# A change to a kernel

A Trainium2 kernel in Tile. Each change is traced through the code before it is run; then its result is given, and at the end why.

## The inputs

From the reference program:

~~~python
D_MODEL = 2048
BATCH = 1
SEQ = 256
DEPTH = 1
GRID_W = 64
CTX_LEN = 256
EPS = 1e-6
ATT_HEADS = 16
ATT_KV_HEADS = 4
ATT_GROUP = ATT_HEADS // ATT_KV_HEADS
ATT_HEAD_DIM = 128
ATT_WIDTH = ATT_HEADS * ATT_HEAD_DIM
ATT_KV_WIDTH = ATT_KV_HEADS * ATT_HEAD_DIM
WINDOW = 128
Q_BLOCK = 128
ROPE_BASE = 10000.0
HG_HEADS = 16
HG_EXPAND = 128
HG_HEAD_V = 128
HG_FDIM = HG_HEADS * HG_EXPAND
HG_VDIM = HG_HEADS * HG_HEAD_V
CHUNK = 64
LB_REST_INIT = 1.5
N_BRANCH = 2
OFF_ATT_Q = 0
OFF_ATT_K = OFF_ATT_Q + ATT_WIDTH
OFF_ATT_V = OFF_ATT_K + ATT_KV_WIDTH
OFF_ATT_G = OFF_ATT_V + ATT_KV_WIDTH
OFF_HG_Q = OFF_ATT_G + ATT_WIDTH
OFF_HG_FF = OFF_HG_Q + HG_FDIM
OFF_HG_FB = OFF_HG_FF + HG_FDIM
OFF_HG_I = OFF_HG_FB + HG_FDIM
OFF_HG_G = OFF_HG_I + HG_VDIM
OFF_MERGE = OFF_HG_G + HG_VDIM
IN_COLS = OFF_MERGE + N_BRANCH * D_MODEL
kernel_name = 'hybrid_hgrn2_swa_sink_block'
_drawn_inputs = setup_inputs
def setup_inputs(seed: int = 0) -> dict:
    key = jax.random.key(seed)
    ks = jax.random.split(key, 17)
    f32 = jnp.float32
    nrm = lambda k, shape: jax.random.normal(k, shape, dtype=f32)
    return {
        'x': nrm(ks[0], (BATCH, SEQ, D_MODEL)),
        'c': nrm(ks[1], (BATCH, D_MODEL)),
        'ctx': nrm(ks[2], (BATCH, CTX_LEN, D_MODEL)),
        'c_ctx': nrm(ks[3], (D_MODEL,)),
        'w_ada': nrm(ks[4], (DEPTH, D_MODEL, 3 * D_MODEL)) * (0.5 * D_MODEL ** -0.5),
        'b_ada': nrm(ks[5], (DEPTH, 3 * D_MODEL)) * 0.02,
        'norm_gain': 1.0 + 0.02 * nrm(ks[6], (DEPTH, D_MODEL)),
        'w_in': nrm(ks[7], (DEPTH, D_MODEL, IN_COLS)) * D_MODEL ** -0.5,
        'b_merge': nrm(ks[8], (DEPTH, N_BRANCH, D_MODEL)) * 0.02,
        'lb_logits_fwd': (0.1 * nrm(ks[9], (DEPTH + 1, HG_FDIM))).at[-1].add(LB_REST_INIT),
        'lb_logits_bwd': (0.1 * nrm(ks[10], (DEPTH + 1, HG_FDIM))).at[-1].add(LB_REST_INIT),
        'hgrn_norm_gain': 1.0 + 0.02 * nrm(ks[11], (DEPTH, HG_VDIM)),
        'w_o_hgrn': nrm(ks[12], (DEPTH, HG_VDIM, D_MODEL)) * HG_VDIM ** -0.5,
        'sink_logits': nrm(ks[13], (DEPTH, ATT_HEADS)) * 0.5,
        'w_o_attn': nrm(ks[14], (DEPTH, ATT_WIDTH, D_MODEL)) * ATT_WIDTH ** -0.5,
        'w_out': nrm(ks[15], (DEPTH, D_MODEL, D_MODEL)) * D_MODEL ** -0.5,
        'final_norm_gain': 1.0 + 0.02 * nrm(ks[16], (D_MODEL,)),
    }
def setup_inputs(seed=0):
    import zlib
    import numpy as np
    out = dict(_drawn_inputs(seed))
    spreads = {}
    factors = {'ctx': 6.502,
     'c_ctx': 3.121,
     'b_ada': 5.965,
     'norm_gain': 8.0,
     'b_merge': 21.596,
     'lb_logits_fwd': 2.936,
     'lb_logits_bwd': 2.984,
     'hgrn_norm_gain': 39.943,
     'sink_logits': 8.0,
     'final_norm_gain': 8.418}
    for name, (base, spread) in spreads.items():
        noise = np.random.default_rng([zlib.crc32(name.encode()), seed]).standard_normal(out[name].shape)
        drawn = base * np.exp(spread * noise) if base else spread * noise
        out[name] = jnp.asarray(drawn.astype(out[name].dtype))
    for name, factor in factors.items():
        out[name] = (out[name] * factor).astype(out[name].dtype)
    return out
~~~

## The kernel

This version passes the check below. Parts that the changes do not touch are left out, as marked.

~~~python
from contextlib import ExitStack
import concourse.bass as bass
import concourse.tile as tile
from concourse import mybir
from concourse._compat import with_exitstack
F32 = mybir.dt.float32
F32R = mybir.dt.float32r
U8 = mybir.dt.uint8
AF = mybir.ActivationFunctionType
ALU = mybir.AluOpType
PSUM = bass.MemoryType.PSUM
P = 128
D = 2048
T = 256
KT = D // P
HD = 128
# ... lines 17 to 19 left out
C_Q, C_K, C_V, C_G = 0, 2048, 2560, 3072
C_HQ, C_FF, C_FB, C_HI, C_HG = 5120, 7168, 9216, 11264, 13312
C_MA, C_MB = 15360, 17408
# ... lines 23 to 29 left out
def block_kernel(ctx: ExitStack, tc: tile.TileContext, x, c, cx, c_ctx, w_ada, b_ada, norm_gain, w_in,
# ... lines 31 to 33 left out
    def pl(name, bufs=1, **kw):
        return tc.tile_pool(name=name, bufs=bufs, **kw)
    few = ctx.enter_context(pl("few", side="right"))
    fp = ctx.enter_context(pl("fp", side="right"))
    pad = ctx.enter_context(pl("pad"))
    base = ctx.enter_context(pl("base"))
    wp = ctx.enter_context(pl("wp"))
    pj = ctx.enter_context(pl("pj", 4, space=PSUM))
    ps = ctx.enter_context(pl("ps", 1, space=PSUM))
    dram = ctx.enter_context(pl("dram", space=bass.MemoryType.DRAM))
    def row_bcast(src, n):
        return bass.AP(src.tensor, src.offset, [[0, P], [1, n]])
    def wload(w, row0, nk, col0, ncol, rp=None):
        raw = (rp or wp).tile([P, 1024], F32, tag="raw", name="raw", bufs=8 if rp else 4)
        rv = raw[:, : len(col0) * nk * ncol].rearrange("p (g k c) -> p g k c", g=len(col0), k=nk)
        for g, co in enumerate(col0):
            nc.sync.dma_start(rv[:, g], w[row0: row0 + nk * P, co: co + ncol].rearrange("(k p) c -> p k c", p=P))
        return raw, rv
    def wchunk(w, row0, nk, col0, ncol):
        cl = col0 if isinstance(col0, tuple) else (col0,)
        raw, rv = wload(w, row0, nk, cl, ncol)
        h = wp.tile([P, 1024], F32R, tag="wh", name="wh", bufs=3)
# ... lines 56 to 69 left out
    def proj_tok_g(w, col0, src, toks):
        banks = [bank() for _ in toks]
        for k0 in range(0, KT, 2):
            h, lo = wchunk(w, k0 * P, 2, col0, 512)
            for i, t in enumerate(toks):
                for j in range(2):
                    mm3(banks[i], src(k0 + j, t), (h[:, j, :], lo[:, j, :]), k0 + j == 0, k0 + j == KT - 1)
            yield len(toks) * 6 * 512
        return banks
    def result(g):
        while True:
            try:
                next(g)
            except StopIteration as e:
                return e.value
    def proj_tok(*a):
        return result(proj_tok_g(*a))
    def proj_col_chunk(banks, ch, k0, ntok, nk=4, j0=0):
        h, lo = ch
        for i in range(2):
            cs = slice(i * P, (i + 1) * P)
            for j in range(j0, j0 + nk):
                kt = k0 + j
                mm3(banks[i][:, :ntok], (h[:, j, cs], lo[:, j, cs]), (xH[:, kt, :ntok], xL[:, kt, :ntok]),
                    kt == 0, kt == KT - 1)
    def proj_col_g(w, col0):
        banks = [bank() for _ in range(2)]
        for k0 in range(0, KT, 4):
            proj_col_chunk(banks, wchunk(w, k0 * P, 4, col0, 256), k0, 512)
            yield 24 * 512
        return banks
    def proj_col_x_g(w, col0):
        banks = [bank() for _ in range(2)]
        for k0 in range(0, KT, 4):
            h, lo = wchunk(w, k0 * P, 4, col0, 256)
            for i in range(2):
                cs_ = slice(i * P, (i + 1) * P)
                for j in range(4):
                    kt = k0 + j
                    def both():
                        pe.matmul(banks[i].rearrange("p (a t) -> p a t", a=2), h[:, j, cs_], xHL[:, :, kt, :T],
                                  start=kt == 0, stop=kt == KT - 1)
                    if kt == 0:
                        both()
                    pe.matmul(banks[i][:, :T], lo[:, j, cs_], xH[:, kt, :T], start=False, stop=False)
                    if kt:
                        both()
            yield 24 * T
        return banks
    def halves_sum(bank_, tag, bufs):
        o = base.tile([P, 512], F32, tag=tag, name="hsum", bufs=bufs)
        act.activation(o[:, :T], bank_[:, T:], AF.Copy)
        dve.tensor_tensor(o[:, :T], bank_[:, :T], o[:, :T], op=ALU.add)
        return o[:, :T]
# ... lines 124 to 129 left out
    xHL = base.tile([P, 2, KT, 512], F32R, tag="xHL", name="xHL")
# ... lines 131 to 136 left out
        return f"al{turn[0] + 1}"
    def rstd_of(ss, n, rs):
        w = ss.shape[1]
        pool.tensor_scalar(rs, ss, 1.0 / n, EPS, op0=ALU.mult, op1=ALU.add)
        pool.tensor_tensor(rs, rs, mhalf[:, :w], op=ALU.pow)
# ... lines 142 to 149 stand in the diff
                dve.tensor_scalar(acc, wr[:, j, :], cc, None, op0=ALU.mult)
            else:
                dve.scalar_tensor_tensor(acc, wr[:, j, :], cc, acc, op0=ALU.mult, op1=ALU.add)
    def gate_end(acc, g):
        tq = ps.tile([P, 512], F32, tag="o" if g == 2 else "tp", name="tqg")
        for q in range(4):
            pe.transpose(tq[:, q * P: (q + 1) * P], acc[:, q * P: (q + 1) * P], ident)
# ... lines 157 to 160 left out
    def forget(banks, d, h0, F):
        for i in range(2):
            sg = base.tile([P, 512], F32, tag="sm", name="sg", bufs=3)
            act.activation(sg, banks[i], AF.Sigmoid)
            dve.tensor_scalar(F[:, i, :], sg, lbc[:, 2 + d, h0 + i: h0 + i + 1],
                              lbc[:, d, h0 + i: h0 + i + 1], op0=ALU.mult, op1=ALU.add)
    cg = pad.tile([P, KT], F32, name="cg")
    gcol = few.tile([P, KT], F32, name="gcol")
    gate_rows = dram.tile([KT, P], F32, name="gate_rows")
    F_dr = [[dram.tile([P, 1024], F32, name=f"F{d}_{n}") for n in range(8)] for d in range(2)]
    v_dr = [[dram.tile([P, 1024], F32, name=f"v{g}_{t}") for t in range(2)] for g in range(4)]
# ... lines 172 to 178 stand in the diff
        mod = st.tile([P, 2, KT, 2], F32, name="mod")
        rows = st.tile([48, P], F32, name="rows")
        rows2 = st.tile([80, P], F32, name="rows2")
        crow = st.tile([48, P], F32, name="crow")
        csig = st.tile([32, P], F32, name="csig")
        ssx = st.tile([P, 4], F32, name="ssx")
        ssy = st.tile([P, 4, 4], F32, name="ssy")
        rsx = st.tile([P, 4], F32, name="rsx")
        st.tile([P, 416], F32, name="space")
        X = st.tile([P, 4, D], F32, name="X")
        rv = lambda a: a.rearrange("(r p) -> r p", p=P)
        with tc.high_priority(3 * PRIO):
# ... lines 191 to 196 left out
            act.activation(csig, crow[:32], AF.Sigmoid)
            dve.tensor_tensor(crow[:32], csig, crow[:32], op=ALU.mult)
            tp = ps.tile([P, 512], F32, tag="tp", name="tp")
            pe.transpose(tp[:, :48], crow, ident[:48, :48])
            dve.tensor_copy(gcol, tp[:, 32:48])
            dve.tensor_copy(cg, tp[:, 0:16])
            pool.memset(cT, 0.0)
            dve.tensor_copy(cT[:, :, 0:2], tp[:, :32].rearrange("p (i k) -> p k i", i=2))
        nc.gpsimd.dma_start(rows[0:32, :], b_ada[0:4096].rearrange("(r p) -> r p", p=P))
        nc.gpsimd.dma_start(rows[32:48, :], rv(norm_gain))
        tp = ps.tile([P, 512], F32, tag="tp", name="tp")
        pe.transpose(tp[:, :48], rows, ident[:48, :48])
        dve.tensor_copy(cols[:, :48], tp[:, :48])
        dve.tensor_scalar(cols[:, 16:32], cols[:, 16:32], 1.0, None, op0=ALU.add)
        dgx = base.tile([P, 512], F32, tag="bb", name="dgx", bufs=2)
        ones = base.tile([P, 512], F32, tag="bb", name="onesx", bufs=2)[:, :P]
        pool.memset(ones, 1.0)
        rsb = fp.tile([P, 2, 512], F32, tag="acc", name="rsb")[:, 0, :]
        def turn_x(i):
            for n in range(4):
                junk = base.tile([P, 512], F32, tag="sm", name="junk", bufs=3)
# ... lines 218 to 220 left out
                else:
                    dve.scalar_tensor_tensor(junk, h, 1.0, h, op0=ALU.mult, op1=ALU.mult,
                                             accum_out=ssy[:, i, n: n + 1])
            with tc.high_priority(PRIO):
                dve.tensor_reduce(ssx[:, i: i + 1], ssy[:, i, :], mybir.AxisListType.X, ALU.add)
                rstd_of(ssx[:, i: i + 1], D, rsx[:, i: i + 1])
                dve.tensor_scalar(dgx[:, i * P: (i + 1) * P], ident, rsx[:, i: i + 1], None, op0=ALU.mult)
            for n in range(4):
# ... lines 229 to 232 left out
                if n % 2:
                    act.activation(blk, tk, AF.Copy)
                else:
                    dve.tensor_copy(blk, tk)
        def spread_rs():
            pr_ = ps.tile([P, 512], F32, tag="al2", name="prs")
            pe.matmul(pr_, ones, dgx, start=True, stop=True)
            with tc.high_priority(2 * PRIO):
                act.activation(rsb, pr_, AF.Copy)
        def modulation(k, n):
            w = n * P
            pa = ps.tile([P, 512], F32, tag="al1", name="pa")
            for k0 in range(0, KT, 4):
                rv_ = st.tile([P, 2, 4, 256], F32, tag="raw", name="raw", bufs=4)[:, :, :, :w]
                for s_ in range(2):
                    src = w_ada[k0 * P: (k0 + 4) * P, s_ * D + k * P: s_ * D + k * P + w]
# ... lines 249 to 253 left out
            part = base.tile([P, 512], F32, tag="bb", name="part", bufs=2)
# ... lines 255 to 260 left out
            tq = ps.tile([P, 512], F32, tag="tp", name="tq")
# ... lines 262 to 276 left out
            xm = base.tile([P, 512], F32, tag="sm", name="xm", bufs=3)
# ... lines 278 to 294 left out
            tb = ps.tile([P, 512], F32, tag="tp", name="tp")
# ... lines 296 to 310 left out
        def first_highs(u, n):
            tg, nb = FIRST[u % 3]
            f = [wp.tile([P, 1024], F32R, tag=tg_, name=tg_, bufs=3)[:, : n * 512] for tg_ in ("wh", "wl")]
# ... lines 314 to 350 left out
        def take(g, n):
            for _ in range(n):
                next(g, None)
        def rest(n):
            idle = ps.tile([P, 512], F32, tag="tp", name="idle")
# ... lines 356 to 365 left out
        with tc.manual_schedule(engines={mybir.EngineType.PE, mybir.EngineType.SP, mybir.EngineType.Activation,
                                         mybir.EngineType.DVE}):
            unit = modulation(*UNITS[0])
            for i in range(4):
                rest(8)
                take(unit, 1)
# ... lines 372 to 374 left out
            take(unit, 1)
            rest(4)
            take(unit, 9)
            rest(16)
            first = [(bank(), bank()), (bank(), bank()),
                     tuple(ps.tile([P, 512], F32, tag=tg, name="pf") for tg in ("o", "al2"))]
            plan = {0: 2, 2: 3, 3: 9}
            for u, (k, n) in enumerate(UNITS):
# ... lines 383 to 386 left out
                after = iter(())
# ... lines 388 to 391 left out
                for i, _ in enumerate(first_pieces(first, u, k, n)):
                    take(after, plan.get(i, 0))
                    if i == 3 and u + 1 < len(UNITS):
                        first_loads(u + 1, *UNITS[u + 1])
        with tc.manual_schedule(engines={mybir.EngineType.PE, mybir.EngineType.SP}):
            for b, (d, h0) in enumerate(((0, 0), (1, 0), (0, 2))):
                tg, nb = FIRST[b]
                ff = fp.tile([P, 2, 512], F32, tag=tg, name="ff", bufs=nb)
# ... lines 400 to 403 left out
        mkf = wp.tile([P, 1024], F32, tag="raw", name="mkf", bufs=4)[:, : 32 * len(LEVELS)]
# ... lines 405 to 410 left out
        return bank() if i < 4 else ps.tile([P, 512], F32, tag=("tp", "o", "al1", "al2")[i - 4], name="pm")
# ... lines 412 to 415 left out
    def run(g):
        for _ in g:
            pass
    def output_gate(g):
        bg = yield from proj_tok_g(w_in, C_HG + 512 * g, x_st, range(2))
        for t in range(2):
            sg = base.tile([P, 512], F32, tag="sm", name="sgg", bufs=3)
            act.activation(sg, bg[t], AF.Sigmoid)
            dve.tensor_tensor(sg, bg[t], sg, op=ALU.mult)
            nc.gpsimd.dma_start(hg_dr[g][:, t * 512: (t + 1) * 512], sg)
    def gates():
        for g in range(4):
            for k0 in range(0, KT, 2):
                gate_chunk(accT[:, 0, :], g, k0)
                yield
            gate_end(accT[:, 0, :], g)
        yield
        tg = ps.tile([P, 512], F32, tag="tp", name="tgr")
        pe.transpose(tg[:KT, :P], gcol, ident)
# ... lines 435 to 440 stand in the diff
            return sp.tile([P, 1024], F32, tag="T", name="T", bufs=2)
        def token_sums(g):
            def a(h, kh):
                return [X[:, 8 * kh + 4 * g: 8 * kh + 4 * g + 4, :].rearrange("p k (a h t) -> p k a h t", a=2, h=2)
                        [:, :, :, h, :].bitcast(F32) for X in (xH, xL)]
            def v(t):
                return t.rearrange("p (k a t) -> p k a t", k=4, a=2)
            def put(i, t):
                ks = slice(4 * g, 4 * g + 4)
                dst = [S[:, z, i, ks, :].rearrange("p k t -> p (k t)") for z in range(2)]
                act.activation(dst[0], t, AF.Copy)
                dve.tensor_tensor(dst[1], t, dst[0].bitcast(F32), op=ALU.subtract)
            def step(out, x_, y_, op):
# ... lines 454 to 456 left out
            step(v(p), a21[0], a22[0], ALU.add)
            step(v(q), a21[1], a22[1], ALU.add)
            step(p, p, q, ALU.add)
            put(0, p)
            step(v(q), v(p), a11[0], ALU.subtract)
            step(v(q), v(q), a11[1], ALU.subtract)
            put(1, q)
            for i, b in ((3, a12), (2, a22)):
                step(v(p), b[0], v(q), ALU.subtract)
                step(v(p), v(p), b[1], ALU.add)
# ... lines 467 to 489 left out
        def two(src):
            h = wp.tile([P, 1024], F32R, tag="wh", name="wh", bufs=3)
            lo = wp.tile([P, 1024], F32R, tag="wl", name="wl", bufs=3)
            with tc.high_priority(PRIO):
                act.activation(h, src, AF.Copy)
                dve.tensor_tensor(lo, src, h.bitcast(F32), op=ALU.subtract)
            return h, lo
        def quad_col(d, h0):
            co = (C_FF, C_FB)[d] + h0 * HD
            b = {n: wload(w_in, 1024 * (n[0] == "2"), 8, (co + HD * (n[1] == "2"),), HD)[0]
                 for n in ("11", "12", "22", "21")}
            m_ = [bank8() for _ in range(3)]
            into = {0: (0, True), 1: (1, True), 2: (0, False), 3: (1, False), 4: (0, False), 5: (2, True), 6: (0, False)}
            sg = [base.tile([P, 512], F32, tag="sm", name="sg", bufs=3) for _ in range(2)]
            s15 = fp.tile([P, 2, 512], F32, tag="F1", name="s15")
# ... lines 505 to 508 left out
            for (i, _, mv), src in zip(ORDER, combos(b)):
# ... lines 510 to 517 left out
                with tc.high_priority(2 * PRIO):
                    if i < 2:
                        act.activation(s15[:, i, :], m_[i], AF.Copy)
                    elif i == 2:
                        su = base.tile([P, 512], F32, tag="bb", name="su", bufs=2)
                        act.activation(su, m_[0], AF.Copy)
                    elif i == 3:
                        joined(m_[1], su, half(sg[1], 0))
                    elif i == 4:
                        joined(m_[0], s15[:, 1, :], half(sg[1], 1))
                    elif i == 5:
                        joined(m_[2], s15[:, 0, :], half(sg[0], 0))
                    else:
                        act.activation(half(sg[0], 1), pairs_of(m_[0][:, T:]), AF.Copy)
                        dve.tensor_tensor(half(sg[0], 1), pairs_of(m_[0][:, :T]), half(sg[0], 1), op=ALU.add)
            F = fp.tile([P, 2, 512], F32, tag="F0", name="F0", bufs=2)
            for i in (1, 0):
                act.activation(sg[i], sg[i], AF.Sigmoid)
# ... lines 536 to 541 stand in the diff
            sn = {}
            def add(o, x_, y_):
                dve.tensor_tensor(o, x_, y_, op=ALU.add)
            def done_with(i):
                def place(t, c):
                    return out[t][:, :, c * T: (c + 1) * T]
                with tc.high_priority(2 * PRIO):
                    if i < 2:
                        sn[i] = base.tile([P, 512], F32, tag="sm", name="sn", bufs=3)
                        act.activation(sn[i], m_[i], AF.Copy)
                    elif i == 2:
                        sn[2] = base.tile([P, 512], F32, tag="bb", name="sn", bufs=2)
                        add(sn[2], m_[2], sn[0])
                    elif i == 3:
                        sn[3] = base.tile([P, 512], F32, tag="bb", name="sn", bufs=2)
# ... lines 557 to 565 left out
            for s in range(2):
                b = {n: wload(w_in, 1024 * (n[0] == "2") + 512 * s, 4, (col0 + T * (n[1] == "2"),), T)[0]
                     for n in ("11", "12", "22", "21")}
                for (i, _, st_), src in zip(ORDER, combos(b)):
# ... lines 570 to 572 left out
                    for k in range(4):
                        sh, sl = [st_(4 * s + k)[:, z] for z in range(2)]
                        for z in range(2):
                            o = m_[i][:, z * T: (z + 1) * T]
                            pe.matmul(o, sh[:, z, :], h[:, k, :], start=s == 0 and k == 0 and z == 0, stop=False,
                                      skip_group_check=True)
                            pe.matmul(o, sh[:, z, :], lo[:, k, :], start=False, stop=False, skip_group_check=True)
                            pe.matmul(o, sl[:, z, :], h[:, k, :], start=False, stop=s == 1 and k == 3 and z == 1,
# ... lines 581 to 586 stand in the diff
            bv0 = proj_tok(w_in, C_HI, x_st, range(4))
            for g in range(2):
                token_sums(g)
            for t in range(2):
                vo = fp.tile([P, 2, 512], F32, tag="F0", name="vo", bufs=2)
                with tc.high_priority(2 * PRIO):
                    act.activation(vo[:, 0, :], bv0[t], AF.Copy)
# ... lines 594 to 605 stand in the diff
        if late is not None:
            pool.tensor_copy(bb[:, 0:1], late)
        nc.gpsimd.dma_start(bb, row_bcast(b_merge[row: row + 1, n * 512: (n + 1) * 512], 512))
        return bb
    hp = ctx.enter_context(pl("hg", reuse_waits="tile"))
    bH = hp.tile([P, KT, T], F32R, name="bH")
    bL = hp.tile([P, KT, T], F32R, name="bL")
# ... lines 613 to 615 left out
    def ctx_decay(F):
        rev = lambda a: bass.AP(a.tensor, a.offset + T - 2, [list(a.ap[0]), [-1, T - 1]])
        for d in range(2):
            e = base.tile([P, 512], F32, tag="sm", name="e", bufs=3).rearrange("p (h t) -> p h t", h=2)
            for i in range(2):
                if d == 0:
                    pool.memset(e[:, i, T - 1: T], 1.0)
                    dve.tensor_tensor_scan(rev(e[:, i, 0: T - 1]), rev(F[0][:, i, T + 1: 512]), zeros[:, : T - 1], 1.0,
                                           ALU.mult, ALU.add)
                else:
                    pool.memset(e[:, i, 0:1], 1.0)
                    dve.tensor_tensor_scan(e[:, i, 1:T], F[1][:, i, T: 511], zeros[:, : T - 1], 1.0, ALU.mult, ALU.add)
            dve.scalar_tensor_tensor(F[d][:, :, T:], F[d][:, :, T:], -1.0, e, op0=ALU.add, op1=ALU.mult)
    def pair(g, p, grp, F, banks_q):
        h0 = 4 * g + 2 * p
        v, vc, _ = grp
# ... lines 632 to 641 left out
        for i in range(2):
            qs = halves_sum(banks_q[i], "sm", 3)
            qi = qT[:, i * T: (i + 1) * T]
            act.activation(qi, qs, AF.Sigmoid)
            dve.tensor_tensor(qi, qi, qs, op=ALU.mult)
        dve.tensor_tensor(v3(A[:, 2, :]), v3(qT), F[0][:, :, 0:T], op=ALU.mult)
        dve.tensor_tensor(v3(A[:, 1, :]), v3(qT), F[1][:, :, 0:T], op=ALU.mult)
# ... lines 649 to 655 left out
        kslot = {1: Kmt[:, 0], 2: Kmt[:, 1], 4: fc[0], 8: Kmt[:, 0], 16: qk[:, 0], 32: F[0][:, :, :T], 64: accT[:, 1]}
        qslot = {1: fc[1], 2: accT[:, 1], 8: Kmt[:, 1], 16: qk[:, 1], 32: fc[0]}
        def copies(b):
            for slots, a in ((kslot, 0), (qslot, 1)):
                if b in slots:
                    dst, src = slots[b], mix(a, 3 - 2 * a, 0, 512, b)
                    if len(dst.shape) == 3:
                        for h in range(2):
                            act.activation(dst[:, h].rearrange("p (n two b) -> p n two b", two=2, b=b),
                                           mix(a, 3 - 2 * a, h * T, T, b), AF.Copy)
                    else:
                        act.activation(dst.rearrange("p (n two b) -> p n two b", two=2, b=b), src, AF.Copy)
        def cut(slot, t0, n):
            return slot[:, t0 // T, t0 % T: t0 % T + n] if len(slot.shape) == 3 else slot[:, t0: t0 + n]
        def level(al, c0, b):
# ... lines 671 to 685 left out
        def keep(al, c0, b):
            if b == 64:
                for c in range(2):
                    hf = slice(64 * c, 64 * c + 64)
# ... lines 690 to 698 left out
        def spread():
            for g in range(4):
                rows = slice(32 * g, 32 * g + 32)
                for z in range(2):
                    c0 = 32 * (g ^ z)
# ... lines 704 to 772 left out
        for al, c0, b in ((a3, 0, 8), (a3, P, 16), (a3, 2 * P, 32), (a4, 0, 64)):
# ... lines 774 to 779 left out
        KT = Kmt[:, 0, :]
        act.activation(KT, kt, AF.Copy)
        for al, c0, b in ((a3, 0, 8), (a3, P, 16), (a3, 2 * P, 32), (a4, 0, 64)):
# ... lines 783 to 787 left out
        for d in range(2):
            for i in range(2):
                c0 = (2 * d + i) * HD
                pe.matmul(own[:, c0: c0 + HD], KT[:, c0: c0 + HD], v[:, d, (2 * p + i) * HD: (2 * p + i + 1) * HD],
                          start=True, stop=True)
        for d in range(2):
            for i in range(2):
                c0 = (2 * d + i) * HD
# ... lines 796 to 815 left out
        for t in range(2):
            for i in range(2):
                dve.scalar_tensor_tensor(ot[:, t, i, :], ob[:, t, i, :], rs[:, 2 * t + i: 2 * t + i + 1],
                                         grp[2][:, t, (2 * p + i) * HD: (2 * p + i + 1) * HD],
                                         op0=ALU.mult, op1=ALU.mult)
        def turned():
            to = ps.tile([P, 2, 2, HD], F32, tag="tp", name="to")
# ... lines 823 to 825 left out
            for i in range(2):
# ... lines 827 to 829 left out
                act.activation(bH[:, h, :], tv, AF.Copy, scale=gc)
                dve.scalar_tensor_tensor(bL[:, h, :], tv, gc, bH[:, h, :].bitcast(F32), op0=ALU.mult, op1=ALU.subtract)
        done[:] = [turned]
    done = []
    STEP = 24 * 512
    def weave(g, filler):
        ahead = 0
        for want in g:
            ahead -= want * STEP
            while ahead < 0:
                got = next(filler, None)
# ... lines 841 to 843 left out
        run(filler)
    def alternate(g, filler, n):
        for _ in g:
            for _ in range(n):
                next(filler, None)
        run(filler)
    def load_values(g, grp):
        grp[:2] = [hp.tile([P, 2, 512], F32, tag=tg, name=tg) for tg in ("v", "vc")]
        for t in range(2):
            dv = v_dr[g][t].rearrange("p (a c) -> p a c", a=2)
            for z in (1, 0):
                nc.gpsimd.dma_start(grp[z][:, t, :], dv[:, z, :])
    def load_gate(g, grp):
        grp[2] = hp.tile([P, 2, 512], F32, tag="gate", name="gate")
        nc.gpsimd.dma_start(grp[2].rearrange("p t c -> p (t c)"), hg_dr[g])
    def merge_out(row, n):
        bm = yield from proj_tok_g(w_in, (C_MA, C_MB)[row] + n * 512, x_st, range(2))
        bb = bias_row(row, n)
        for t in range(2):
            sg = base.tile([P, 512], F32, tag="sm", name="sgm", bufs=3)
            dve.tensor_tensor(sg, bm[t], bb, op=ALU.add)
            act.activation(sg, sg, AF.Sigmoid)
            nc.gpsimd.dma_start((ma_dr, mb_dr)[row][n][:, t * 512: (t + 1) * 512], sg)
    def rope(dst, src, t):
        cos = cs[:, K_COS + t * HD: K_COS + (t + 1) * HD].unsqueeze(1).to_broadcast([P, 4, HD])
        dve.tensor_tensor(dst, src.rearrange("p (h d) -> p h d", h=4), cos, op=ALU.mult)
        tmp = base.tile([P, 4, 2, 2, 32], F32, tag="bb", name="rt", bufs=2)
        sv = src.rearrange("p (h a s d) -> p h a s d", h=4, a=2, s=2)
        sn = cs[:, K_SIN + t * HD: K_SIN + (t + 1) * HD].rearrange("p (a s d) -> p a s d", a=2, s=2)
        for s in range(2):
            dve.tensor_tensor(tmp[:, :, :, s, :], sv[:, :, :, 1 - s, :],
                              sn[:, :, s, :].unsqueeze(1).to_broadcast([P, 4, 2, 32]), op=ALU.mult)
        tf = tmp.rearrange("p h a s d -> p h (a s d)")
        dve.tensor_tensor(dst, dst, tf, op=ALU.add)
    XH, XL = xH[:, :, T:], xL[:, :, T:]
# ... lines 879 to 898 stand in the diff
            nc.gpsimd.dma_start(F[d].rearrange("p i t -> p (i t)"), F_dr[d][n])
# ... lines 900 to 913 stand in the diff
            got = next(side, None)
            if got is None:
                break
            units += got
            if F is None and n < 7 and units >= 4 * STEP:
                F = load_forgets(n + 1)
            yield got
        if n < 7:
            F = F or load_forgets(n + 1)
            res[:] = [F, (yield from proj_col_x_g(w_in, C_HQ + 2 * (n + 1) * HD))]
        else:
            run(side)
# ... lines 926 to 933 stand in the diff
    def merge_gate(bm, n, row, dst):
        bb = biases.pop((row, n), None)
        if bb is None:
            bb = bias_row(row, n)
        for t in range(2):
# ... lines 939 to 946 stand in the diff
        for n in range(8):
            if n % 2 == 0:
                load_values(n // 2, grps[n // 2])
                load_gate(n // 2, grps[n // 2])
# ... lines 951 to 956 stand in the diff
        sl = slice(t * P, (t + 1) * P)
        return bH[:, kt, sl], bL[:, kt, sl]
    def part_a(n):
        by = proj_tok_g(w_oh, n * 512, b_st, range(2))
        for z in range(4):
            take(gate, 1)
            for _ in range(2):
                next(by)
        by = result(by)
        for t in range(2):
            dve.tensor_tensor(y[n][:, t, :], by[t], y[n][:, t, :], op=ALU.mult)
    for n in range(4):
        y[n] = hp.tile([P, 2, 512], F32, tag="vc", name="y") if n == 3 else \
            fp.tile([P, 2, 512], F32, tag="F0" if n < 2 else "F1", name="y", bufs=2 if n < 2 else 1)
# ... lines 971 to 973 left out
    run(gate)
    def k_mov(j):
        return XH[:, 2 * j: 2 * j + 2, :], XL[:, 2 * j: 2 * j + 2, :]
    def v_st(kt, j):
        r, co = 8 + 2 * kt + j // 2, (j % 2) * HD
        return XH[:, r, co: co + HD], XL[:, r, co: co + HD]
    sgb = {}
    Q_TAGS = (("v", "qk"), ("gate", "so"))
    G_TAGS = ((hp, "Km"), (fp, "acc"))
    def gt_tile(j, shape, name):
        po, tg = G_TAGS[j % 2]
        return po.tile(shape, F32, tag=tg, name=name)
    at = hp
    with tc.manual_schedule(engines={mybir.EngineType.PE}):
        sk = few.tile([P, 16], F32, name="sk")
# ... lines 989 to 995 stand in the diff
                for t in range(2):
                    for j in range(4):
                        pe.transpose(tks[t][:, j * P: (j + 1) * P], kr[:, 2 * z + t, j, :], ident)
                for t in range(2):
# ... lines 1000 to 1008 stand in the diff
                tk = ps.tile([P, 512], F32, tag="o", name="tkq")
                for i in range(4):
                    pe.transpose(tk[:, i * P: (i + 1) * P], qr[:, i, :], ident)
                qh, ql = [X[:, t].rearrange("p h t -> p (h t)") for X in st["q"]]
# ... lines 1013 to 1036 stand in the diff
                j, t, i = n // 8, n // 4 % 2, n % 4
                h = 4 * j + i
                sc = ps.tile([P, 512], F32, tag=alt(), name="sc")
                mm3(sc.rearrange("p (a k) -> p a k", a=2), [X[:, t, i, :] for X in sts[j]["q"]], k_mov(j), True, True)
                mt = sc[:, (1 - t) * P: (2 - t) * P]
                tri = cs[:, K_TRI + t * P: K_TRI + (t + 1) * P]
# ... lines 1043 to 1045 left out
                dve.tensor_scalar(mx[:, 1:2], mx[:, 0:1], sk[:, h: h + 1], -1.0, op0=ALU.max, op1=ALU.mult)
                pr = base.tile([P, 512], F32, tag="sm", name="pr", bufs=3)
# ... lines 1048 to 1051 left out
                act.activation(pr, pr, AF.Copy, scale=mx[:, 2:3])
                prs[n] = pr
            def turned(n):
                i = n % 4
                if i == 0:
                    pTs[n // 4] = [at.tile([P, 4, 4, P], F32R, tag=tg, name="pT") for tg in ("A", "X2")]
                pT = pTs[n // 4]
                tk = ps.tile([P, 4, P], F32, tag="tp", name="tkp")
                for q in range(4):
                    pe.transpose(tk[:, q, :], prs[n][:, q * P: (q + 1) * P], ident)
                split(pT[0][:, :, i, :], pT[1][:, :, i, :], tk)
            def values(m):
# ... lines 1064 to 1068 left out
                br = base.tile([P, 4, P], F32, tag="bb", name="br", bufs=2)
                dve.tensor_tensor(br, ob.rearrange("p (h t) -> p h t", h=4), sts[j]["g"][:, :, t * P: (t + 1) * P],
                                  op=ALU.mult)
                hs = slice(4 * j, 4 * j + 4)
                split(bH[:, hs, t * P: (t + 1) * P], bL[:, hs, t * P: (t + 1) * P], br)
            for n in range(35):
                if n < 32:
                    with tc.high_priority(2 * PRIO):
                        scores(n)
                yield
                with tc.high_priority(2 * PRIO):
                    if n % 4 == 2 and n > 2:
                        values(n // 4 - 1)
# ... lines 1082 to 1100 stand in the diff
    for t in range(2):
        nc.sync.dma_start(xv[t], x[t * P: (t + 1) * P, :])
        nc.sync.dma_start(fg[t], row_bcast(fin_gain[t * 1024: (t + 1) * 1024], 1024))
        nc.gpsimd.dma_start(gt[t], row_bcast(gate_rows[8 * t: 8 * t + 8, :], 1024))
    def part_b(n):
        by = proj_tok(w_oa, n * 512, b_st, range(2))
        for t in range(2):
            yt = base.tile([P, 512], F32, tag="sm", name="yt", bufs=3)
            dve.tensor_tensor(yt, by[t], sgb[n][:, t, :], op=ALU.mult)
            dve.tensor_tensor(y[n][:, t, :], y[n][:, t, :], yt, op=ALU.add)
        tks = [ps.tile([P, 4, P], F32, tag=tg, name="tky") for tg in ("tp", "o")]
# ... lines 1112 to 1114 left out
                    pe.transpose(tks[t][:, i, :], y[n][:, t, i * P: (i + 1) * P], ident)
        for t in range(2):
            ks = slice(4 * n, 4 * n + 4)
            split(XH[:, ks, t * P: (t + 1) * P], XL[:, ks, t * P: (t + 1) * P], tks[t])
    for n in range(4):
# ... lines 1120 to 1129 stand in the diff
        return XH[:, kt, sl], XL[:, kt, sl]
    fin = few.tile([P, 16], F32, name="fin")
    ssf = fin[:, :10].rearrange("p (t n) -> p t n", t=2)
    rsf = fin[:, 10:12]
    def settle(t, bo, c0, width, slot):
        cl = slice(c0, c0 + width)
        ch = slice(c0 % 1024, c0 % 1024 + width)
        ht = base.tile([P, 512], F32, tag="bb", name="ht", bufs=2)[:, :width]
        dve.tensor_tensor(ht, bo, gt[c0 // 1024][:, ch], op=ALU.mult)
        dve.tensor_tensor(xv[t][:, cl], xv[t][:, cl], ht, op=ALU.add)
        sq = base.tile([P, 512], F32, tag="sm", name="fsq", bufs=3)[:, :width]
        act.activation(sq, xv[t][:, cl], AF.Square, accum_out=ssf[:, t, slot: slot + 1])
        dve.tensor_tensor(xv[t][:, cl], xv[t][:, cl], fg[c0 // 1024][:, ch], op=ALU.mult)
    lw = [fp.tile([P, 4, 256], F32, tag=tg, name="lw", bufs=nb) for tg, nb in FIRST] + \
# ... lines 1144 to 1147 left out
    def last_weights(i):
        ks = slice(4 * i, 4 * i + 4)
        dve.tensor_tensor(lw[i], lw[i], gt[1][:, 768:].unsqueeze(1).to_broadcast([P, 4, 256]), op=ALU.mult)
        split(bH[:, ks, :], bL[:, ks, :], lw[i])
    for n in range(3):
        bo = [bank() for _ in range(2)]
        for k0 in range(0, KT, 2):
            h, lo = wchunk(w_out, k0 * P, 2, n * 512, 512)
            for t in range(2):
                for j in range(2):
                    mm3(bo[t], y_st(k0 + j, t), (h[:, j, :], lo[:, j, :]), k0 + j == 0, k0 + j == KT - 1)
# ... lines 1159 to 1163 left out
    bo = [bank() for _ in range(2)]
    for k0 in range(0, KT, 4):
        h, lo = wchunk(w_out, k0 * P, 4, D - 512, 256)
        for t in range(2):
            for j in range(4):
                mm3(bo[t][:, :256], y_st(k0 + j, t), (h[:, j, :], lo[:, j, :]), k0 + j == 0, k0 + j == KT - 1)
    for t in range(2):
# ... lines 1171 to 1173 left out
        dve.tensor_scalar(tot, tot, 1.0 / D, EPS, op0=ALU.mult, op1=ALU.add)
    for t in range(2):
        be = bank()
        with tc.manual_schedule(engines={mybir.EngineType.PE}):
            for kt in range(KT):
                mm3(be[:, :256], y_st(kt, t), (bH[:, kt, :], bL[:, kt, :]), kt == 0, kt == KT - 1)
        with tc.high_priority(PRIO):
# ... lines 1181 to 1183 left out
            sq = base.tile([P, 512], F32, tag="sm", name="fsq", bufs=3)[:, :256]
            dve.tensor_tensor_reduce(sq, xe, xe, 1.0 / D, fin[:, 12 + t: 13 + t], op0=ALU.mult, op1=ALU.add,
                                     accum_out=rs)
            pool.tensor_tensor(rs, rs, mhalf[:, :1], op=ALU.pow)
        for c0, c1, on_act in ((0, 512, True), (512, 1024, False), (1024, 1536, True), (1536, D, False)):
            o_ = xv[t][:, c0: c1]
            if on_act:
                act.activation(o_, o_, AF.Copy, scale=rs)
            else:
                e = min(c1, D - 256)
                dve.tensor_scalar(xv[t][:, c0: e], xv[t][:, c0: e], rs, None, op0=ALU.mult)
                if e < c1:
                    dve.scalar_tensor_tensor(xv[t][:, e: c1], xv[t][:, e: c1], rs, fg[1][:, e - 1024: c1 - 1024],
                                             op0=ALU.mult, op1=ALU.mult)
            (nc.scalar if on_act else nc.sync).dma_start(out[t * P: (t + 1) * P, c0: c1], o_)
# ... lines 1199 to 1243 left out
~~~

## The check

Each version is built for the chip and then run in the instruction-level simulator with its race detector on. The run must end, and the outputs must be finite and agree with the reference within bounds. A version can fail by a data race, a semaphore race, a deadlock, NaN or inf, wrong values, a read of memory that it has not written, or a refusal by the build. The simulator fills memory that was never written with NaN and refuses most reads of bytes that still belong to an earlier tile. Tile gives a tile its slot at its first write; tiles of one tag take their slots in the order in which the code first writes them, while other ready work may be reordered; a deadlock over slots is found when the kernel is built. The race detector takes semaphore waits and drains, with what follows from them, as order. Queue order serves between TensorE's matmuls and transposes, except in the row-tile case below; on another engine it does not order a compute instruction's write after an earlier compute instruction's read, whatever the distance. It also counts as data races, when nothing orders them, two engines on one PSUM bank and 32-partition quadrant, reads included; two matmuls from different row tiles of one tiling mode into one bank and quadrant; and two Pool instructions in which different Q7 cores both read or both write the same 16 partitions, the cores being counted from each operand's start partition. A wait on an engine's compute instruction covers its earlier compute instructions. Most reads of SBUF or PSUM bytes last written under another tensor's name are refused, padding included.

## Change 1, to the kernel above

~~~diff
--- before.py
+++ after.py
@@ -142,8 +142,14 @@
     def x_st(kt, t):
         sl = slice(t * P, (t + 1) * P)
         return xH[:, kt, sl], xL[:, kt, sl]
+    wg_at = []
     def gate_chunk(acc, g, k0):
-        wr = wload(w_ada, k0 * P, 2, (4096 + 512 * g,), 512)[1][:, 0]
+        if wg_at:
+            wr = fp.tile([P, 2, 512], F32, tag=wg_at[0], name="wg", bufs=wg_at[1])
+            nc.sync.dma_start(wr, w_ada[k0 * P: (k0 + 2) * P, 4096 + 512 * g: 4608 + 512 * g]
+                              .rearrange("(k p) c -> p k c", p=P))
+        else:
+            wr = wload(w_ada, k0 * P, 2, (4096 + 512 * g,), 512)[1][:, 0]
         for j in range(2):
             cc = cg[:, k0 + j: k0 + j + 1]
             if k0 + j == 0:
@@ -172,7 +178,8 @@
     hg_dr = [dram.tile([P, 1024], F32, name=f"hg{g}") for g in range(4)]
     ma_dr = [dram.tile([P, 1024], F32, name=f"ma{n}") for n in range(4)]
     mb_dr = [dram.tile([P, 1024], F32, name=f"mb{n}") for n in range(4)]
-    k_dr = dram.tile([P, 2048], F32, name="k_dr")
+    kv_dr = [[dram.tile([P, 1024], F32, name=f"kv{i}_{t}") for t in range(2)] for i in range(2)]
+    cg_dr = [dram.tile([P, 1024], F32, name=f"cg{j}") for j in range(3)]
     FIRST = (("F0", 2), ("F1", 1), ("F0", 2))
     with pl("st", reuse_waits="tile") as st:
         cT = st.tile([P, KT, 32], F32, name="cT")
@@ -435,6 +442,8 @@
         grow_ = base.tile([P, 512], F32, tag="sm", name="grow", bufs=3)
         act.activation(grow_[:KT, :P], tg[:KT, :P], AF.Copy)
         nc.gpsimd.dma_start(gate_rows, grow_[:KT, :P])
+    accT = fp.tile([P, 2, 512], F32, tag="acc", name="acc")
+    gate = gates()
     with pl("sp", reuse_waits="tile") as sp:
         S = sp.tile([P, 2, 4, 8, T], F32R, name="S")
         def tmp():
@@ -536,6 +545,8 @@
                 act.activation(F[:, i, :], sg[i], AF.Identity, scale=lbc[:, 2 + d, h0 + i: h0 + i + 1],
                                bias=lbc[:, d, h0 + i: h0 + i + 1])
             nc.gpsimd.dma_start(F_dr[d][h0 // 2], F.rearrange("p i t -> p (i t)"))
+            wg_at[:] = ["F0", 2]
+            take(gate, 1)
         def quad_tok(col0, dst):
             m_ = [None] * 7
             out = [fp.tile([P, 2, 512], F32, tag="F0", name="vo", bufs=2) for _ in range(2)]
@@ -581,6 +592,8 @@
                                       skip_group_check=True)
                     if s == 1:
                         done_with(i)
+                wg_at[:] = ["F1", 1]
+                take(gate, 1)
             for t in range(2):
                 nc.gpsimd.dma_start(dst[t], out[t].rearrange("p a c -> p (a c)"))
         with tc.manual_schedule(engines={mybir.EngineType.PE}):
@@ -594,12 +607,14 @@
                     dve.tensor_copy(vo[:, 1, :], bv0[2 + t])
                 nc.gpsimd.dma_start(v_dr[0][t], vo.rearrange("p a c -> p (a c)"))
             run(output_gate(0))
+            for g in range(1, 4):
+                quad_tok(C_HI + 512 * g, v_dr[g])
+            for i, co in enumerate((C_K, C_V)):
+                quad_tok(co, kv_dr[i])
             for n in range(1, 8):
                 for d in range(2):
                     if (d, n) != (0, 1):
                         quad_col(d, 2 * n)
-            for g in range(1, 4):
-                quad_tok(C_HI + 512 * g, v_dr[g])
     biases = {}
     def bias_row(row, n, late=None):
         bb = base.tile([P, 512], F32, tag="bb", name="bb", bufs=2)
@@ -879,20 +894,22 @@
     def split(dh, dl, src, **kw):
         act.activation(dh, src, AF.Copy, **kw)
         dve.tensor_tensor(dl, src, dh.bitcast(F32), op=ALU.subtract)
-    def attn_keys():
-        bk = yield from proj_tok_g(w_in, C_K, x_st, range(4))
+    def attn_values():
         for t in range(4):
-            kr_ = base.tile([P, 512], F32, tag="sm", name="kr", bufs=3)
-            if t < 2:
-                rope(kr_.rearrange("p (h d) -> p h d", h=4), bk[t], t)
-            else:
-                act.activation(kr_, bk[t], AF.Copy)
-            nc.gpsimd.dma_start(k_dr[:, t * 512: (t + 1) * 512], kr_)
-    def attn_values():
-        bv = yield from proj_tok_g(w_in, C_V, x_st, range(4))
-        for t in range(4):
+            vr = base.tile([P, 512], F32, tag="sm", name="vr", bufs=3)
+            nc.gpsimd.dma_start(vr, kv_dr[1][t % 2][:, (t // 2) * 512: (t // 2 + 1) * 512])
             rows = slice(8 + 2 * t, 10 + 2 * t)
-            split(XH[:, rows, :], XL[:, rows, :], bv[t].rearrange("p (r c) -> p r c", r=2))
+            split(XH[:, rows, :], XL[:, rows, :], vr.rearrange("p (r c) -> p r c", r=2))
+    def attn_gates(j):
+        for hf in range(2):
+            bg = yield from proj_col_x_g(w_in, C_G + 512 * j + 256 * hf)
+            for i, b in enumerate(bg):
+                gs = halves_sum(b, "bb", 2)
+                sg = base.tile([P, 512], F32, tag="sm", name="sga", bufs=3)[:, :T]
+                act.activation(sg, gs, AF.Sigmoid)
+                dve.tensor_tensor(sg, sg, gs, op=ALU.mult)
+                c0 = (2 * hf + i) * T
+                nc.gpsimd.dma_start(cg_dr[j][:, c0: c0 + T], sg)
     def load_forgets(n):
         F = [fp.tile([P, 2, 512], F32, tag=f"F{d}", name=f"F{d}", bufs=2 - d) for d in range(2)]
         for d in (1, 0):
@@ -900,14 +917,12 @@
         ctx_decay(F)
         return F
     def side_work():
-        for step in ((output_gate(1), merge_out(0, 0), output_gate(2)), (attn_keys(),),
-                     (merge_out(0, 1), output_gate(3), merge_out(0, 2)),
-                     (merge_out(0, 3), merge_out(1, 2), merge_out(1, 3)), (attn_values(),)):
-            for g in step:
-                yield from g
-                yield 0
+        for g in (output_gate(1), merge_out(0, 0), output_gate(2), merge_out(0, 1), merge_out(0, 2), output_gate(3),
+                  merge_out(0, 3), merge_out(1, 1), merge_out(1, 2), merge_out(1, 3), attn_gates(1), attn_gates(2)):
+            yield from g
+            yield 0
     side = side_work()
-    SIDE = (13, 14, 9, 13, 14, 13, 14, 9)
+    SIDE = (13, 13, 13, 13, 13, 13, 13, 17)
     def inputs(n, res):
         units, F = 0, None
         for _ in range(SIDE[n]):
@@ -926,8 +941,8 @@
     def with_gates(filler):
         for got in filler:
             count[0] += got
-            if count[0] >= 3 * STEP:
-                count[0] -= 3 * STEP
+            if count[0] >= 4 * STEP:
+                count[0] -= 4 * STEP
                 next(gate, None)
             yield got
     y = [None] * 4
@@ -939,8 +954,8 @@
             dve.tensor_tensor(dst[:, t, :], bm[t], bb, op=ALU.add)
             act.activation(dst[:, t, :], dst[:, t, :], AF.Sigmoid)
     with tc.manual_schedule(engines={mybir.EngineType.PE}):
-        accT = fp.tile([P, 2, 512], F32, tag="acc", name="acc")
-        gate, count = gates(), [0]
+        wg_at[:] = []
+        count = [0]
         grps = [[None] * 3 for _ in range(4)]
         res = [load_forgets(0), None]
         res[1] = result(proj_col_x_g(w_in, C_HQ))
@@ -951,6 +966,8 @@
             nxt = [None] * 2
             weave(pair(n // 2, n % 2, grps[n // 2], *res), with_gates(inputs(n, nxt)))
             res = nxt
+            if n == 0:
+                attn_values()
         for f in done:
             f()
     def b_st(kt, t):
@@ -989,7 +1006,13 @@
         pool.tensor_copy(sk[:, 0:1], gcol[:, 0:1])
         nc.gpsimd.dma_start(sk, row_bcast(sink, 16))
         kr = at.tile([P, 4, 4, HD], F32, tag="A", name="kr")
-        nc.gpsimd.dma_start(kr.rearrange("p t h d -> p (t h d)"), k_dr)
+        kx = at.tile([P, 2, 512], F32, tag="gate", name="kx")
+        for t in range(2):
+            kd = kv_dr[0][t].rearrange("p (a c) -> p a c", a=2)
+            nc.gpsimd.dma_start(kx[:, t, :], kd[:, 0, :])
+            nc.gpsimd.dma_start(kr[:, 2 + t].rearrange("p h d -> p (h d)"), kd[:, 1, :])
+        for t in range(2):
+            rope(kr[:, t], kx[:, t, :], t)
         def keys():
             for z in range(2):
                 tks = [ps.tile([P, 512], F32, tag=tg, name="tkk") for tg in ("tp", "o")]
@@ -1000,9 +1023,10 @@
                     dst = [X[:, z: 8: 2, t * P: (t + 1) * P] for X in (XH, XL)]
                     split(dst[0], dst[1], tks[t].rearrange("p (j t) -> p j t", j=4))
                 yield
-        def group_in(j, st):
-            bq = yield from proj_tok_g(w_in, C_Q + 512 * j, x_st, range(2))
+        def turner(j, st, bq):
             def turn_q(t):
+                if t == 0:
+                    st["q"] = [at.tile([P, 2, 4, P], F32R, tag=tg, name="qTa") for tg in Q_TAGS[j % 2]]
                 qr = base.tile([P, 4, HD], F32, tag="bb", name="qr", bufs=2)
                 rope(qr, bq[t], t)
                 yield
@@ -1013,24 +1037,38 @@
                 with tc.high_priority(2 * PRIO):
                     act.activation(qh, tk, AF.Copy, scale=HD ** -0.5)
                     dve.scalar_tensor_tensor(ql, tk, HD ** -0.5, qh.bitcast(F32), op0=ALU.mult, op1=ALU.subtract)
-            turning = [turn_q(t) for t in range(2)]
-            next(turning[0])
-            st["q"] = [at.tile([P, 2, 4, P], F32R, tag=tg, name="qTa") for tg in Q_TAGS[j % 2]]
+            for t in range(2):
+                yield from turn_q(t)
+                yield
+        def gates_in(j, st, turning):
             st["g"] = gt_tile(j, [P, 4, T], "ga")
             for hf in range(2):
                 bg = proj_col_x_g(w_in, C_G + 512 * j + 256 * hf)
-                for k0 in range(0, KT, 4):
+                for _ in range(4):
                     next(bg)
                     yield
-                    if (hf, k0) == (0, 0):
-                        next(turning[1])
-                    if hf == 0 and k0 in (4, 12):
-                        next(turning[k0 // 8], None)
+                    next(turning, None)
                 for i, b in enumerate(result(bg)):
                     gs = halves_sum(b, "bb", 2)
                     gi = st["g"][:, 2 * hf + i, :]
                     act.activation(gi, gs, AF.Sigmoid)
                     dve.tensor_tensor(gi, gi, gs, op=ALU.mult)
+        def gates_at(j, st):
+            st["g"] = gt_tile(j, [P, 4, T], "ga")
+            nc.gpsimd.dma_start(st["g"].rearrange("p h t -> p (h t)"), cg_dr[j])
+        def queries(j, st, turning, then=None):
+            g = proj_tok_g(w_in, C_Q + 512 * j, x_st, range(2))
+            for k in range(8):
+                next(g)
+                yield
+                next(turning, None)
+                if k == 3 and then:
+                    then()
+            return turner(j, st, result(g))
+        def group_in(j, st):
+            turning = yield from queries(j, st, iter(()))
+            next(turning)
+            yield from gates_in(j, st, turning)
         def attend(sts):
             prs, pTs = {}, {}
             def scores(n):
@@ -1082,19 +1120,23 @@
                     if 2 <= n < 34:
                         turned(n - 2)
                 yield
-        def gates_b(n):
-            sgb[n] = yield from proj_tok_g(w_in, C_MB + n * 512, x_st, range(2))
         def fill(sts):
-            for j in range(1, 4):
-                yield from group_in(j, sts[j])
-            yield from gates_b(0)
-            sg0 = gt_tile(0, [P, 2, 512], "sgb")
-            merge_gate(sgb[0], 0, 1, sg0)
-            sgb[0] = sg0
-            yield from gates_b(1)
+            gates_at(1, sts[1])
+            turning = yield from queries(1, sts[1], iter(()))
+            turning = yield from queries(2, sts[2], turning)
+            turning = yield from queries(3, sts[3], turning, lambda: gates_at(2, sts[2]))
+            yield from gates_in(3, sts[3], turning)
+            sgb[0] = yield from proj_tok_g(w_in, C_MB, x_st, range(2))
         sts = [{} for _ in range(4)]
         alternate(keys(), group_in(0, sts[0]), 4)
-        alternate(attend(sts), fill(sts), 1)
+        filler = fill(sts)
+        for i, _ in enumerate(attend(sts)):
+            if i < 13 or i % 2:
+                next(filler, None)
+        run(filler)
+        sg0 = gt_tile(0, [P, 2, 512], "sgb")
+        merge_gate(sgb[0], 0, 1, sg0)
+        sgb[0] = sg0
     xv = [at.tile([P, D], F32, tag=tg, name="xv") for tg in ("A", "X2")]
     fg = [at.tile([P, 1024], F32, tag=tg, name="fg") for tg in Q_TAGS[0]]
     gt = [at.tile([P, 1024], F32, tag=tg, name="gt") for tg in Q_TAGS[1]]
@@ -1120,10 +1162,7 @@
         part_b(n)
         if n < 3:
             sgn = gt_tile(n + 1, [P, 2, 512], "sgb")
-            if n == 0:
-                merge_gate(sgb[1], 1, 1, sgn)
-            else:
-                nc.gpsimd.dma_start(sgn.rearrange("p t c -> p (t c)"), mb_dr[n + 1])
+            nc.gpsimd.dma_start(sgn.rearrange("p t c -> p (t c)"), mb_dr[n + 1])
             sgb[n + 1] = sgn
     def y_st(kt, t):
         sl = slice(t * P, (t + 1) * P)
~~~

### Trace

1. Hunks in order.
- `gate_chunk`: a w_ada chunk goes to an fp tile (tag in `wg_at`, [P,2,512], 4 KiB) or to `raw`.
- DRAM: `k_dr` is replaced by `kv_dr` (2x2) and `cg_dr` (3).
- `accT` (fp, "acc") and `gate` are made before pool `sp`.
- `quad_col`: one gate step on tag F0 after the F store. `quad_tok`: one gate step on tag F1 at the end of each `s` trip.
- The three value `quad_tok` calls move ahead, two more are added for K and V, then come the `quad_col` calls.
- `attn_keys` goes. `attn_values` loads from DRAM. `attn_gates` is new. SIDE, the side list and the 4*STEP threshold change.
- `accT` and `gate` leave the pair block, `wg_at` is cleared, and `attn_values()` runs after pair 0.
- `kx` (tag "gate"), kr loads, `turner`, `gates_in`, `gates_at`, `queries`, the new `fill` and its pacing; `sgb[1]` now comes from `mb_dr`.

2. `wg` tiles. Two k-blocks of 512 fit [P,2,512], and `wr[:, j, :]` reads each half. In `quad_tok` both F0 slots hold `out`, so F1 is used; its other user in the `sp` block, `s15`, is in `quad_col`. In `quad_col` F1 is `s15` and F0 has two slots, F and wg. Each wg is freed by two DVE operations that need only `cg` and `accT`. No wait on later work is visible there.

3. `accT`. Tag "acc" was last `rsb` in the st phase. The first gate write is `tensor_scalar` at k0 + j == 0, so the accumulator is never read before it is written. Pair code uses accT[:, 1] and the gate uses accT[:, 0].

4. Gate steps by number. `gates` yields after each chunk and calls `gate_end` on the next resume. Chunks 1 to 8 belong to g = 0, so step 9 runs `gate_end(accT, 0)`. Steps per quad_tok: value groups 1,2; 3,4; 5,6; K 7,8; V 9 (s=0) and 10 (s=1). Thirteen quad_col steps give 11 to 23.

5. Step 9 therefore lies between the s = 0 and s = 1 matmuls of the V call. `gate_end` takes `ps.tile(... tag="o" if g == 2 else "tp")`, thus "tp", and ps was opened with one buffer per tag. Its transposes are on PE, inside `tc.manual_schedule(engines={PE})`, so they stand in PE order before the s = 1 matmuls. Is "tp" held then?

6. `quad_tok` keeps `m_ = [None] * 7`. Each group opens with `start=s == 0 and k == 0 and z == 0` and closes with `stop=s == 1 ...`, and `done_with(i)` runs only `if s == 1`. So seven accumulators live across the end of s = 0. `bank8` hands out four pj banks and then "tp", "o", "al1", "al2": eight banks in all. Seven are held, so "tp" is free only if it is the single bank left over.

7. Which one is left? The lines that set `i` in `bank8` and fill `m_` are left out. If the count begins at 0 and cycles by 8 with seven per call, the five calls take 0-6, 7-13, 14-20, 21-27 and 28-34. The V call's indices mod 8 are 4,5,6,7,0,1,2, so index 3, a pj bank, is free and index 4, "tp", is held. A count that steps before use would give 5,6,7,0,1,2,3 and leave "tp" free. The printed lines do not decide between these, though only one of eight phases is safe.

8. Under the held case, the transposes need the "tp" slot. Its release needs `done_with` for that product, which needs s = 1 matmuls queued behind the transposes on PE. That is a cycle over slots, found at build. The second `gate_end` (step 17) follows the seventh quad_col, whose banks are already read by evacuations in the code before it, so no cycle arises there.

9. Later gate ends. Step 25 runs `gate_end(…, 2)` on tag "o". Units are 6144 each and 4*STEP is eight units, so steps 24 and 25 fall at units 8 and 16, both within inputs(0), which has 13 + 4 = 17. In the old code, 3*STEP gave about 22 steps over the pairs, so g = 2 fell in `part_a`. Now "o" is requested in pair 0's filler; who holds "o" in `pair` there is largely left out. This is a second possible slot cycle, not decided.

10. Side work. Twelve entries of 8 + 1 yields give 108; SIDE sums to 7*13 + 17 = 108. Thus `cg_dr`, `ma_dr` and `mb_dr[1..3]` are all written before use.

11. K and V layout. `kv_dr[i][t]` holds x tokens at a = 0 and context at a = 1, as with `v_dr`. `attn_values` reads t % 2 and t // 2, which matches. It overwrites xH and xL columns T: of rows 8-15; later projections read only :T, and the full readers (`token_sums` and range(4) among them) come earlier. `kr[:, 2+t]` is the context and `rope(kr[:, t], kx[:, t, :], t)` fills the rest, so no unwritten bytes are read.

12. Attention pacing. Filler calls 1-13 fall at i = 0-12, then on odd i. turner(1) runs at calls 10-13 (i = 9-12), before scores(8) at i = 16. turner(2) runs at calls 18-21 (i = 21-27), before scores(16) at i = 32. turner(3) runs at calls 26-29 (i = 37-43), before scores(24) at i = 48. `gates_at(2)` is issued at call 21 (i = 27), after values(1) at n = 10 has last read ga of group 0. ga of group 3 is first written after i = 43, past values(3) at n = 18. pj banks peak at two bq plus two new, four in all. These close.

13. Weighing. Data layout, counts and tile lifetimes agree. The weak place is a single-buffer PSUM tag requested in mid-accumulation with seven of eight banks open. With the natural count from 0 it deadlocks when the kernel is built; the pair-0 "o" request adds to the risk. The forecast is a deadlock, with real doubt because the counter line is not printed.

Verdict before the run: it deadlocks (chance of passing: 37 in 100).

### Result

The version deadlocked.

~~~text
DeadlockException: Deadlock detected!
Tile wg_3950 (needed by I-3951, InstDMACopy from kernel.py::149) is waiting for a slot of tag 'F1' of pool 'fp' (bufs=1); all of that tag's slots are held by wg_3724.
Tile raw_3958 (needed by I-3959, InstDMACopy from kernel.py::50) is waiting for a slot of tag 'raw' (without tag= or offset=, a tile's tag is its name) of pool 'wp' (bufs=4); all of that tag's slots are held by raw_3730, raw_3732, raw_3734, raw_3956.
Tile tqg_3716 (needed by I-3717, InstMatmult from kernel.py::162) is waiting for a slot of tag 'tp' of pool 'ps' (bufs=1); all of that tag's slots are held by pm_3513.
Tile wh_3829 (needed by I-3831, InstActivation from kernel.py::503) is waiting for a slot of tag 'wh' (without tag= or offset=, a tile's tag is its name) of pool 'wp' (bufs=3); all of that tag's slots are held by wh_3737, wh_3768, wh_3799.
If the tiles on a line above must be live at the same time, raise bufs= for their tag or give some of them another tag.
  line 1279, in kernel: with tile.TileContext(nc, schedule_with_timeline_sim=True) as tc:
~~~

## Trying a fix

Steps 5 to 8 found it. `tqg_3716` is the `gate_end` tile of step 9 of the gate, in the V call; `pm_3513` is the open product that holds the one "tp" slot. `wg_3950`, `raw_3958` and `wh_3829` are blocked behind this cycle.

~~~diff
--- before.py
+++ after.py
@@ -593,6 +593,6 @@
                     if s == 1:
                         done_with(i)
-                wg_at[:] = ["F1", 1]
-                take(gate, 1)
+            wg_at[:] = ["F1", 1]
+            take(gate, 2)
             for t in range(2):
                 nc.gpsimd.dma_start(dst[t], out[t].rearrange("p a c -> p (a c)"))
~~~

Both gate steps of a `quad_tok` call now follow its last `done_with`, so the transposes of `gate_end` wait only for products already evacuated. The count stays 10 plus 13, and no space is added. The second `wg` waits for two DVE operations on the first, whose inputs come earlier. Still open is step 25, which asks for "o" at the sixteenth unit of pair 0; the left-out lines of `pair` decide that. Chance of passing: 70 in 100.

The patched version passed the check.

The run confirms that nothing holds "tp" for good once both gate steps follow the `s` loop; the patched version was not run on a chip. The patch cures the fault and gives up the gate chunk between the two `s` trips of each `quad_tok` call, while the ten steps remain. It also shows that the "o" request in pair 0, left open by the forecast, closes in the build. No other printed place needs the same mend.

## Why change 1 failed

The rule is that work placed in PE order must not ask for a PSUM slot whose release needs matmuls queued behind it. It comes from the one-buffer `ps` pool, the manual PE schedule and the message. Before the change, `quad_tok` took no gate step: `gates()` was created in the pair block, after all the split accumulations were closed.

On a chip. The build stops while the instructions are being ordered, so no program exists and nothing reaches a chip.

The trace in hindsight. The forecast was right. Steps 5, 6 and 8 decided it: `gate_end` asks for "tp" while seven accumulators stay open across `s`. Step 7 rested on the left-out counter of `bank8`; the message settles that "tp" was held, by a `pm` tile. Step 2 is false in "No wait on later work is visible there": the first chunk after `gate_end` rewrites `accT`, so its wg in F1 waits for transposes that stand behind the held "tp". This follows from the cycle and does not cause it. Step 9 also miscounts: one of the thirteen draws of `inputs(0)` is the `yield 0` behind `output_gate(1)`, so it carries 12 + 4 = 16 units, not 17, and gate step 25 falls on the last of them. The second doubt of step 9, tag "o" asked for in pair 0, stands unchanged in the patched version, which takes the same ten steps in the five calls and passes.

To carry over. When filler work is inserted inside a loop that keeps PSUM accumulators open from trip to trip, count at which trip the filler asks for a PSUM tag, and check whether open accumulators hold all slots of that tag while PE order puts their closing matmuls behind the request.
